# Prologue rework: first value projection run on unscaled activations, with the RMS row scale applied afterwards

A Trainium2 kernel in raw Bass, reviewed for correctness before it was run.

## The reference

~~~python
import jax, jax.numpy as jnp
from jax import lax
import numpy as np
D_MODEL = 2048
BATCH = 1
SEQ = 256
DEPTH = 1
DEC_BATCH = 8
DEC_SEQ = 4
PAST_LEN = 2048
PAGE_SIZE = 128
D_MIX = D_MODEL
D_CONV = D_MIX // 2
D_POOL = D_MIX - D_CONV
CONV_HEADS = 8
CONV_WIDTH = 31
POOL_WINDOWS = (2, 4, 8, 16)
N_POOL_GROUPS = len(POOL_WINDOWS)
POOL_GROUP_DIM = D_POOL // N_POOL_GROUPS
POOL_MAX_W = max(POOL_WINDOWS)
N_EXPERT_GROUPS = 4
EXPERTS_PER_GROUP = 8
N_EXPERTS = N_EXPERT_GROUPS * EXPERTS_PER_GROUP
TOP_K_IN_GROUP = 2
D_EXPERT = 512
PROJ_COLS = 2 * D_CONV + D_POOL
EPS = 1e-6
kernel_name = "hymba_conv_pool_hiermoe_step"
def rmsnorm(x, g):
    xf = x.astype(jnp.float32)
    y = xf * lax.rsqrt(jnp.mean(xf * xf, axis=-1, keepdims=True) + EPS)
    return (y * g.astype(jnp.float32)).astype(x.dtype)
def layernorm(x, g, b):
    xf = x.astype(jnp.float32)
    mu = jnp.mean(xf, axis=-1, keepdims=True)
    var = jnp.mean(jnp.square(xf - mu), axis=-1, keepdims=True)
    y = (xf - mu) * lax.rsqrt(var + EPS)
    return (y * g.astype(jnp.float32) + b.astype(jnp.float32)).astype(x.dtype)
def conv_mixer(v, gate, buf, w_dw, b_dw, ln_g, ln_b):
    a = v * jax.nn.sigmoid(gate)
    ext = jnp.concatenate([buf.astype(a.dtype), a], axis=1)
    y = lax.conv_general_dilated(
        ext, w_dw[:, None, :], window_strides=(1,), padding='VALID',
        dimension_numbers=('NWC', 'WIO', 'NWC'), feature_group_count=D_CONV)
    y = layernorm(y + b_dw, ln_g, ln_b)
    return jax.nn.silu(y), ext[:, -(CONV_WIDTH - 1):]
def pool_mixer(u, buf, pos0, w_pool, pool_scale):
    B, T, _ = u.shape
    P = POOL_MAX_W - 1
    ext = jnp.concatenate([buf.astype(u.dtype), u], axis=1)
    c = jnp.cumsum(ext.astype(jnp.float32), axis=1)
    c = jnp.pad(c, ((0, 0), (1, 0), (0, 0)))
    pos = pos0 + jnp.arange(T, dtype=jnp.float32)
    means = []
    for g, w in enumerate(POOL_WINDOWS):
        sl = slice(g * POOL_GROUP_DIM, (g + 1) * POOL_GROUP_DIM)
        s = c[:, P + 1:P + 1 + T, sl] - c[:, P + 1 - w:P + 1 - w + T, sl]
        cnt = jnp.minimum(pos + 1.0, float(w))
        means.append(s / cnt[None, :, None])
    mean = jnp.concatenate(means, axis=-1)
    s = (mean - u.astype(jnp.float32)).astype(u.dtype)
    s = s.reshape(B, T, N_POOL_GROUPS, POOL_GROUP_DIM)
    out = jnp.einsum('btgc,gcd->btgd', s, w_pool).reshape(B, T, D_POOL) * pool_scale
    return out, ext[:, -P:]
def hier_moe(h, w_rg, b_rg, w_re, b_re, w_gate, w_up, w_down):
    B, T, D = h.shape
    hf = h.reshape(-1, D)
    N = hf.shape[0]
    glog = (hf @ w_rg).astype(jnp.float32) + b_rg.astype(jnp.float32)
    gprob = jax.nn.softmax(glog, axis=-1)
    g_sel = jnp.argmax(glog, axis=-1)
    p_g = jnp.take_along_axis(gprob, g_sel[:, None], axis=-1)
    elog = ((hf @ w_re).astype(jnp.float32) + b_re.astype(jnp.float32)).reshape(N, N_EXPERT_GROUPS, EXPERTS_PER_GROUP)
    elog_sel = jnp.take_along_axis(elog, g_sel[:, None, None], axis=1)[:, 0]
    top_v, top_i = lax.top_k(elog_sel, TOP_K_IN_GROUP)
    w_top = jax.nn.softmax(top_v, axis=-1) * p_g
    expert_id = g_sel[:, None] * EXPERTS_PER_GROUP + top_i
    gates = jnp.sum(jax.nn.one_hot(expert_id, N_EXPERTS, dtype=jnp.float32) * w_top[..., None], axis=1)
    y = jnp.zeros((N, D), jnp.float32)
    for e in range(N_EXPERTS):
        a = jax.nn.silu(hf @ w_gate[e]) * (hf @ w_up[e])
        y = y + gates[:, e:e + 1] * (a @ w_down[e]).astype(jnp.float32)
    return y.astype(h.dtype).reshape(B, T, D)
def layer(x, pos0, conv_buf, pool_buf, g_mix, w_in, w_dw, b_dw, ln_g, ln_b, w_pool, pool_scale, w_out,
          g_ffn, w_rg, b_rg, w_re, b_re, w_gate, w_up, w_down):
    h = rmsnorm(x, g_mix)
    p = h @ w_in
    v, gate, u = p[..., :D_CONV], p[..., D_CONV:2 * D_CONV], p[..., 2 * D_CONV:]
    yc, new_conv = conv_mixer(v, gate, conv_buf, w_dw, b_dw, ln_g, ln_b)
    yp, new_pool = pool_mixer(u, pool_buf, pos0, w_pool, pool_scale)
    x = x + jnp.concatenate([yc, yp], axis=-1) @ w_out
    x = x + hier_moe(rmsnorm(x, g_ffn), w_rg, b_rg, w_re, b_re, w_gate, w_up, w_down)
    return x, new_conv, new_pool
def setup_inputs(seed: int = 0) -> dict:
    key = jax.random.key(seed)
    ks = jax.random.split(key, 24)
    f = jnp.float32
    nrm = lambda k, shape, s: jax.random.normal(k, shape, f) * s
    return {
        "x_prompt": nrm(ks[0], (BATCH, SEQ, D_MODEL), 1.0),
        "x_sample": nrm(ks[1], (DEC_BATCH, DEC_SEQ, D_MODEL), 1.0),
        "state_conv": nrm(ks[2], (DEPTH, DEC_BATCH, CONV_WIDTH - 1, D_CONV), 0.5),
        "state_pool": nrm(ks[3], (DEPTH, DEC_BATCH, POOL_MAX_W - 1, D_POOL), 1.0),
        "g_mix": 1.0 + nrm(ks[4], (DEPTH, D_MODEL), 0.02),
        "w_in": nrm(ks[5], (DEPTH, D_MODEL, PROJ_COLS), D_MODEL ** -0.5),
        "w_dw": nrm(ks[6], (DEPTH, CONV_WIDTH, D_CONV), CONV_WIDTH ** -0.5),
        "b_dw": nrm(ks[7], (DEPTH, D_CONV), 0.02),
        "ln_g": 1.0 + nrm(ks[8], (DEPTH, D_CONV), 0.02),
        "ln_b": nrm(ks[9], (DEPTH, D_CONV), 0.02),
        "w_pool": nrm(ks[10], (DEPTH, N_POOL_GROUPS, POOL_GROUP_DIM, POOL_GROUP_DIM), POOL_GROUP_DIM ** -0.5),
        "pool_scale": 1.0 + nrm(ks[11], (DEPTH, D_POOL), 0.1),
        "w_out": nrm(ks[12], (DEPTH, D_MIX, D_MODEL), 0.5 * D_MIX ** -0.5),
        "g_ffn": 1.0 + nrm(ks[13], (DEPTH, D_MODEL), 0.02),
        "w_rg": nrm(ks[14], (DEPTH, D_MODEL, N_EXPERT_GROUPS), D_MODEL ** -0.5),
        "b_rg": nrm(ks[15], (DEPTH, N_EXPERT_GROUPS), 0.01),
        "w_re": nrm(ks[16], (DEPTH, D_MODEL, N_EXPERTS), D_MODEL ** -0.5),
        "b_re": nrm(ks[17], (DEPTH, N_EXPERTS), 0.01),
        "w_gate": nrm(ks[18], (DEPTH, N_EXPERTS, D_MODEL, D_EXPERT), D_MODEL ** -0.5),
        "w_up": nrm(ks[19], (DEPTH, N_EXPERTS, D_MODEL, D_EXPERT), D_MODEL ** -0.5),
        "w_down": nrm(ks[20], (DEPTH, N_EXPERTS, D_EXPERT, D_MODEL), D_EXPERT ** -0.5),
        "g_final": 1.0 + nrm(ks[21], (D_MODEL,), 0.02),
    }
def reference(x_prompt, x_sample, state_conv, state_pool, g_mix, w_in, w_dw, b_dw, ln_g, ln_b, w_pool,
              pool_scale, w_out, g_ffn, w_rg, b_rg, w_re, b_re, w_gate, w_up, w_down, g_final):
    xp, xs = x_prompt, x_sample
    conv_p, conv_s, pool_p, pool_s = [], [], [], []
    for l in range(DEPTH):
        wl = (g_mix[l], w_in[l], w_dw[l], b_dw[l], ln_g[l], ln_b[l], w_pool[l], pool_scale[l], w_out[l],
              g_ffn[l], w_rg[l], b_rg[l], w_re[l], b_re[l], w_gate[l], w_up[l], w_down[l])
        zc = jnp.zeros((xp.shape[0], CONV_WIDTH - 1, D_CONV), xp.dtype)
        zp = jnp.zeros((xp.shape[0], POOL_MAX_W - 1, D_POOL), xp.dtype)
        xp, ncp, npp = layer(xp, 0, zc, zp, *wl)
        xs, ncs, nps = layer(xs, PAST_LEN, state_conv[l], state_pool[l], *wl)
        conv_p.append(ncp); conv_s.append(ncs); pool_p.append(npp); pool_s.append(nps)
    y_prompt = rmsnorm(xp, g_final)
    y_sample = rmsnorm(xs, g_final)
    return (y_prompt, y_sample, jnp.stack(conv_p), jnp.stack(conv_s), jnp.stack(pool_p), jnp.stack(pool_s))
_drawn_inputs = setup_inputs
def setup_inputs(seed=0):
    import zlib
    import numpy as np
    out = dict(_drawn_inputs(seed))
    spreads = {}
    factors = {'ln_g': 3.552, 'b_rg': 68.228, 'g_final': 21.127, 'ln_b': 10.268, 'b_re': 6.452}
    for name, (base, spread) in spreads.items():
        noise = np.random.default_rng([zlib.crc32(name.encode()), seed]).standard_normal(out[name].shape)
        drawn = base * np.exp(spread * noise) if base else spread * noise
        out[name] = __import__('jax').numpy.asarray(drawn.astype(out[name].dtype))
    for name, factor in factors.items():
        out[name] = (out[name] * factor).astype(out[name].dtype)
    return out
~~~

## The kernel before

This version passed the check below.

Parts that the change does not touch are left out, as marked.

~~~python
import concourse.bass as bass
from concourse import mybir
from contextlib import ExitStack
F32 = mybir.dt.float32
I32 = mybir.dt.int32
ALU = mybir.AluOpType
ACT = mybir.ActivationFunctionType
AXX = mybir.AxisListType.X
P = 128
D = 2048
KT = D // P
SEQ, NSEQ, SLEN = 256, 8, 4
NS = NSEQ * SLEN
NTOK = SEQ + NS
TS = (128, 128, 32)
T0 = (0, 128, 256)
TT = len(TS)
LANDING = (2, 0, 1)
assert sum(TS) == NTOK and T0[2] == SEQ and TS[2] == NS
QC = D // 4
CT = 8
DC = CT * P
W, HC = 31, 30
PERC = 2 * W + 4
HP = 15
AEXT = HC + NTOK
ULINE = HP + SEQ + NSEQ * (HP + SLEN)
SM0 = HP + SEQ
NE, NG, EG = 32, 4, 8
FE = 512
NR = NG + NE
EPS = 1e-6
BIG = 1e30
BLK = 64
CAP = 64
OVP = (2 * NTOK // CAP + 1) // 2
PAIRS = NE // 2
NBLK = 2 * (PAIRS + OVP)
PAD = 4096
AWAKE_START = (7, 4, 2)
AWAKE_SCALE = 8
HISTB = (4, 6, 7, 5, 4, 6)
AWAKE_ROUTE = (4, 2)
ROWB = (2, 3, 4, 0, 1)
SELB = (0, 1, 7, 0)
PARTB = ((0, 1, 6, 7), (4, 5, 2, 3))
GU_WORDS = KT * 2 * FE
WD_WORDS = (FE // P) * D
O_HT = 0
O_UL = O_HT + KT * NTOK
O_HIST = O_UL + CT * ULINE
O_ST = O_HIST + CT * NSEQ * HC
O_PROW = O_ST + CT * NTOK
O_AW = O_PROW + DC
O_HW = O_AW + 2 * AEXT
O_ACC = O_HW + 2 * NSEQ * (HC + SLEN)
O_VW = O_ACC + 2 * NTOK
O_SG = O_VW + 2 * NTOK
assert O_SG + 2 * NTOK <= GU_WORDS and CT * NTOK <= GU_WORDS - O_AW
O_MIX = GU_WORDS
O_WDR = O_MIX + CT * NTOK
O_WS = O_HIST
assert 4 * ULINE <= CT * NSEQ * HC
O_YC = O_MIX + KT * NTOK
O_AK = O_YC + CT * NTOK
AK = HC + NS
UK = HP + NS
O_UK = O_AK + CT * AK
assert 3 * TT * P <= 4 * NTOK and 4 * TT * NBLK <= KT * NR and D // 2 <= 4 * NTOK
assert D <= CT * NTOK and O_YC <= GU_WORDS + 3 * D
assert O_UK + CT * UK <= GU_WORDS + WD_WORDS
WSLOT = KT * 2 * P
# ... lines 73 to 87 left out
def hybrid_decoder_step(nc, x_prompt, x_sample, state_conv, state_pool, g_mix, w_in, w_dw, b_dw, ln_g, ln_b,
# ... lines 89 to 91 left out
    with ctx:
        def sb(name, shape, dt=F32):
            return ctx.enter_context(nc.sbuf_tensor(name, shape, dt))
        def sem(name):
            return ctx.enter_context(nc.semaphore(name))
        yexp_dram = nc.dram_tensor("expert_rows", [NTOK * 4, D // 2], F32).ap()
# ... lines 98 to 165 left out
        dst_i = sb("dst_i", [P, NBLK], I32)
        cur_d = sb("cur_d", [P, 2], I32)
        half = sb("half", [P, 1])
        x1q = sb("x1q", [P, QC])
        cdst = sb("cdst", [P, 2, TT])
        ecmp = sb("ecmp", [P, 2 * OVP, NE])
        eid = sb("eid", [P, 2 * OVP, 1])
        eid_i = sb("eid_i", [P, 2 * OVP + 1], I32)
        ps = [ctx.enter_context(nc.psum_tensor(f"bank{b}", [P, 512], F32)) for b in range(8)]
        def words(t, off, n, parts=P):
            return t[0:parts, off:off + n]
        def dyn(t, off, n, parts=P):
            return t[0:parts, bass.DynSlice(off, n)]
        nmean, lnv, lnr, lnt = (words(lns, a * NTOK, NTOK) for a in range(4))
        ylast = words(lns, 0, D // 2)
        hT = words(arena, O_HT, KT * NTOK).rearrange("p (k t) -> p k t", k=KT)
        uline = words(arena, O_UL, CT * ULINE).rearrange("p (j t) -> p j t", j=CT)
        crow = words(arena, O_ST, 2 * DC, 120).rearrange("p (a c) -> p a c", a=2)
        prow = words(arena, O_PROW, DC, 120)
        prod = ysb[:, :, :].rearrange("p s f -> p (s f)")[:, 0:2 * NS * W].rearrange("p (c t w) -> p c t w", c=2, t=NS)
        sT = words(arena, O_ST, CT * NTOK).rearrange("p (j t) -> p j t", j=CT)
        aw = words(arena, O_AW, 2 * AEXT).rearrange("p (c t) -> p c t", c=2)
        hw = words(arena, O_HW, 2 * NSEQ * (HC + SLEN)).rearrange("p (c s t) -> p c s t", c=2, s=NSEQ)
        acc = words(arena, O_ACC, 2 * NTOK).rearrange("p (c t) -> p c t", c=2)
        vw = words(arena, O_VW, 2 * NTOK).rearrange("p (c t) -> p c t", c=2)
        sg = words(arena, O_SG, 2 * NTOK).rearrange("p (c t) -> p c t", c=2)
        sqw = words(arena, O_AW, CT * NTOK).rearrange("p (j t) -> p j t", j=CT)
        mixT = words(arena, O_MIX, KT * NTOK).rearrange("p (k t) -> p k t", k=KT)
        ws = words(arena, O_WS, 4 * ULINE).rearrange("p (a j t) -> p a j t", a=2, j=2)
        yc = words(arena, O_YC, CT * NTOK).rearrange("p (j t) -> p j t", j=CT)
        ak = words(arena, O_AK, CT * AK).rearrange("p (j t) -> p j t", j=CT)
        uk = words(arena, O_UK, CT * UK).rearrange("p (j t) -> p j t", j=CT)
# ... lines 198 to 201 left out
        wgu_first = words(stage, D, D).rearrange("p (g k f) -> p g k f", g=2, k=2)
        wsl = [words(stage, a * WSLOT, WSLOT).rearrange("p (k c) -> p k c", k=KT) for a in range(2)]
        xgT = words(stage, 0, D).rearrange("p (k s) -> p k s", k=KT)
        xTk = xT[:, :].rearrange("p (k t) -> p k t", k=KT)
        x1p = x1r[:, :, :].rearrange("r t (k p) -> r t p k", k=KT)
        gfin = words(arena, 10 * 1024, D)
        gfq = words(arena, 12 * 1024, QC)
# ... lines 209 to 213 left out
        wdr = words(arena, O_WDR, DC, W)
        diag = words(x1w, 0, TT * P).rearrange("p (t c) -> p t c", t=TT)
        ohw = words(x1w, 0, 2 * TT * P).rearrange("p (c s) -> p c s", c=2 * TT)
        hot = words(x1w, 2 * TT * P, TT * P).rearrange("p (t s) -> p t s", t=TT)
# ... lines 218 to 288 left out
        wd_used = sem("wd_used")
        pvT_ready = sem("pvT_ready")
        xT_ready = sem("xT_ready")
        wdT_ready = sem("wdT_ready")
        hist_ready = sem("hist_ready")
        v_evac = sem("v_evac")
        g_evac = sem("g_evac")
        u_evac = [sem("u_evac0"), sem("u_evac1")]
# ... lines 297 to 301 left out
        wp_ready = sem("wp_ready")
        mix_ready = sem("mix_ready")
        row_evac = sem("row_evac")
        x1_squared = sem("x1_squared")
        sq_added = sem("sq_added")
        norm_mm = sem("norm_mm")
        exp_done = sem("exp_done")
        sl_ready = sem("sl_ready")
        aT_ready = sem("aT_ready")
        y0_ready = sem("y0_ready")
        act_chain = sem("act_chain")
        dve_chain = sem("dve_chain")
        conv_chain = sem("conv_chain")
        diag_ready = sem("diag_ready")
        hT_ready = sem("hT_ready")
        glu_ready = sem("glu_ready")
        centred = sem("centred")
        half_sum = sem("half_sum")
        sum_ready = sem("sum_ready")
        half_sq = sem("half_sq")
        var_ready = sem("var_ready")
        yn_ready = sem("yn_ready")
        wrs_ready = sem("wrs_ready")
        x1_ready = [sem("x1_ready0"), sem("x1_ready1")]
        act_in = sem("act_in")
        pick_ready = sem("pick_ready")
        oh_ready = sem("oh_ready")
        over_ready = sem("over_ready")
        dst_ready = sem("dst_ready")
        hot_ready = sem("hot_ready")
        key_ready = sem("key_ready")
# ... lines 333 to 354 left out
        COL = 2 * P
        @block.sync
        def _(sp):
            sp.dma_start(x1r[0:NS, 2, :], xs_rows).then_inc(x_in[2], 16)
            for t in range(2):
                sp.dma_start(x1r[:, t, :], x_prompt[0, T0[t]:T0[t] + P, :]).then_inc(x_in[t], 16)
            sp.dma_start(wsl[0][:, 0:KT // 2, :], win[:, 0:KT // 2, 0:COL]).then_inc(half_in, 16)
            sp.dma_start(wsl[0][:, KT // 2:KT, :], win[:, KT // 2:KT, 0:COL]).then_inc(slot_in[0], 16)
            sp.dma_start(wsl[1], win[:, :, DC:DC + COL]).then_inc(slot_in[1], 16)
            with sp.Fori(1, 4) as g:
                for a in range(2):
                    sp.wait_ge(vg_mm, 4 * g + 2 * a - 2)
                    sp.dma_start(wsl[a], win[:, :, bass.DynSlice(g * COL + a * DC, COL)]).then_inc(slot_in[a], 16)
            for c in range(4):
                sp.wait_ge(vg_mm if c < 2 else u_mm, 14 + 2 * c if c < 2 else 2 * c - 2)
                sp.dma_start(wsl[c % 2], win[:, :, 2 * DC + (3 - c) * COL:2 * DC + (4 - c) * COL]).then_inc(slot_in[c % 2], 16)
            sp.wait_ge(u_mm, 6)
            sp.dma_start(wsl[0][:, 0:CT, :], wpool).then_inc(slot_in[0], 16)
            def load_gu(e, c, g, s=0):
                k = 2 if s == 1 and c == 0 else 8 * c
# ... lines 375 to 386 left out
            for c in range(8):
# ... lines 388 to 391 left out
                else:
                    sp.wait_ge(o_mm, 2 * c - 2)
                sp.dma_start(wsl[(c + 1) % 2], wout[:, :, c * COL:(c + 1) * COL]).then_inc(slot_in[(c + 1) % 2], 16)
                if c == 1:
                    sp.wait_ge(st_out, 16 * 4)
# ... lines 397 to 455 left out
            for t in range(2):
                for c in range(2):
                    sp.dma_start(yg[:, t, c, :], by_token[T0[t]:T0[t] + P, c * D:(c + 1) * D]).then_inc(yg_in[t][c], 16)
            sp.wait_ge(gu_used, 4 * NE)
            for c in range(2):
                sp.dma_start(yq[:, c, :], by_token[SEQ:NTOK, c * D:(c + 1) * D].rearrange("t (q d) -> q t d", q=4)).then_inc(yq_in[c], 16)
            sp.wait_ge(yq_in[1], 16)
            sp.dma_start(gfin, g_final[None, :].to_broadcast([P, D])).then_inc(gfin_in, 16)
            sp.dma_start(gfq, g_final.rearrange("(q o d) -> q o d", q=4, o=1).to_broadcast([4, NS, QC])).then_inc(gfin_in, 16)
            sp.wait_ge(out_ready, 1)
            sp.dma_start(y_prompt[0, 0:P, :], yg[:, 0, 0, :]).then_inc(fin_out, 16)
            for c in range(2):
                sp.wait_ge(out_ready, 2 + c)
                sp.dma_start(y_prompt[0, P:SEQ, c * (D // 2):(c + 1) * (D // 2)],
                             yg[:, 1, 0, c * (D // 2):(c + 1) * (D // 2)]).then_inc(fin_out, 16)
            sp.wait_ge(out_ready, 4)
            sp.dma_start(y_sample.rearrange("b t (q d) -> q (b t) d", q=4), yq[:, 0, :]).then_inc(fin_out, 16)
            sp.wait_ge(fin_out, 16 * 4)
        @block.tensor
        def _(pe):
            def stay_awake(n, bank=1):
                for _ in range(n):
                    pe.matmul(ps[bank][:, 0:P], ones[:, :], ones[:, :], start=True, stop=True)
            pe.wait_ge(const_ready, 2)
            for i, t in enumerate(LANDING):
                stay_awake(AWAKE_START[i], 6)
                pe.wait_ge(x_in[t], 16)
                n = TS[t]
                for b in range(4):
                    if i:
                        pe.wait_ge(xT_ready, 4 * (i - 1) + b + 1)
                    for k in range(4 * b, 4 * b + 4):
                        last = pe.transpose(ps[b][:, (k % 4) * n:(k % 4 + 1) * n], x1r[0:n, t, k * P:(k + 1) * P], ident[0:n, 0:n])
                    last.then_inc(xT_mm, 1)
            pe.wait_ge(pv_in, 16 * 6)
            pe.transpose(ps[7][:, 0:64], pv[:, :], ident[0:64, 0:64]).then_inc(pvT_mm, 1)
            stay_awake(AWAKE_SCALE, 6)
            pe.wait_ge(diag_ready, 1)
            for t in range(TT):
                last = pe.matmul(ps[4][:, T0[t]:T0[t] + TS[t]], ones[0:TS[t], :], diag[0:TS[t], t, 0:TS[t]], start=True, stop=True)
            last.then_inc(rbc_mm, 1)
            def taps_and_states():
                pe.wait_ge(wdr_in, 16)
                for j in range(CT):
                    last = pe.transpose(ps[5][:, 32 * j:32 * j + W], wdr[:, j * P:(j + 1) * P], ident[0:W, 0:W])
                last.then_inc(wdT_mm, 1)
                pe.wait_ge(st_in, 16 * 3)
                for b in range(4):
                    if b == 3:
                        pe.wait_ge(wdT_ready, 1)
                    for j in (2 * b, 2 * b + 1):
                        for a in range(2):
                            o = (j % 2) * 240 + a * 120
                            last = pe.transpose(ps[HISTB[b]][:, o:o + 120], crow[:, a, j * P:(j + 1) * P], ident[0:120, 0:120])
                    last.then_inc(hist_mm, 1)
                for b in range(2):
                    pe.wait_ge(hist_ready, b + 1)
                    for j in range(4 * b, 4 * b + 4):
                        o = (j % 4) * 120
                        last = pe.transpose(ps[HISTB[4 + b]][:, o:o + 120], prow[:, j * P:(j + 1) * P], ident[0:120, 0:120])
                    last.then_inc(hist_mm, 1)
            def dense(bank, a, cc, rhs, order=range(KT), late=None, each=None, between=None):
                for n, k in enumerate(order):
                    if each:
                        pe.wait_ge(each, k + 1)
                    if late and n == KT // 2:
                        pe.wait_ge(*late)
                    if between and n == KT // 2:
                        between()
                    last = pe.matmul(ps[bank][:, 0:NTOK], wsl[a][:, k, cc * P:(cc + 1) * P], rhs[:, k, :],
                                     start=(n == 0), stop=(n == KT - 1))
                return last
            pe.wait_ge(half_in, 16)
            for cc in range(2):
                dense(cc, 0, cc, hT, late=(slot_in[0], 16) if cc == 0 else None, each=hT_ready if cc == 0 else None).then_inc(vg_mm, 1)
            taps_and_states()
            pe.wait_ge(slot_in[1], 16)
            for cc in range(2):
                dense(2 + cc, 1, cc, hT).then_inc(vg_mm, 1)
            pe.wait_ge(v_evac, 2)
            with pe.Fori(1, 4) as g:
                for a in range(2):
                    pe.wait_ge(slot_in[a], 16 * g + 16)
                    if a:
                        pe.wait_ge(v_evac, 2 * g + 1)
                    for cc in range(2):
                        dense(2 * a + cc, a, cc, hT).then_inc(vg_mm, 1)
                pe.wait_ge(v_evac, 2 * g + 2)
            def channel_sum(bank, parts):
                for j in range(2):
                    last = pe.matmul(ps[bank][:, 0:NTOK], ones[:, :], parts[:, j, :], start=(j == 0), stop=(j == 1))
                return last
            def pool_inputs(m):
                c, r = m % 2, m // 2
                pe.wait_ge(slot_in[c], 16 * (5 + r))
                if r == 0:
                    pe.wait_ge(v_evac if c == 0 else g_evac, CT)
                else:
                    pe.wait_ge(u_evac[c], 2)
                for cc in range(2):
                    if m == 3 and cc == 1:
                        pe.wait_ge(sq_ready, 1)
                        channel_sum(5, sqw[:, 0:2, :]).then_inc(sumsq_mm, 1)
                    dense(2 * c + cc, c, cc, hT, between=sum_of_channels if m == 2 and cc == 1 else None).then_inc(u_mm, 1)
            def sum_of_channels():
                pe.wait_ge(sum_ready, 1)
# ... lines 562 to 572 left out
            for b in range(2):
                for j in range(4 * b, 4 * b + 4):
                    last = pe.transpose(ps[2 + b][0:UK, (j % 4) * P:(j % 4 + 1) * P], uk[:, j, :], ident[:, :])
                last.then_inc(st_mm, 1)
            pe.wait_ge(slot_in[0], 16 * 7)
            pe.wait_ge(nmean_ready, 1)
            pe.wait_ge(var_ready, 1)
# ... lines 580 to 595 left out
            for i in range(6):
                pooled(i)
            pe.wait_ge(slot_in[1], 16 * 7)
            out_half(0, 0)
            pooled(6)
# ... lines 601 to 628 left out
            for n in range(KT):
                a = 1 - n % 4 // 2
                if n % 2 == 0:
                    pe.wait_ge(slot_in[a], 16 * (n // 4) + (16 * 7 if a else 16 * 8))
                if n >= 2:
                    pe.wait_ge(x1_ready[n % 2], n // 2)
# ... lines 635 to 638 left out
                elif n > 1:
                    dense(n % 2, a, n % 2, mixT, between=first_squares if n == KT - 1 else None).then_inc(o_mm, 1)
                if n >= 2 and n % 2 == 0:
                    router(n // 2 - 1)
# ... lines 643 to 645 left out
            square_sums((sq_pair[1][:, 1, :],))
            pe.matmul(ps[7][:, 0:TT], zero[:, :], ones[:, 0:TT], start=False, stop=True).then_inc(norm_mm, 1)
            token_rows(1)
            token_rows(2)
            pe.wait_ge(both_ready, 1)
            pe.wait_ge(logT_ready, 1)
            for t in range(TT):
# ... lines 653 to 670 left out
            pe.wait_ge(row_evac, 4 * TT)
            pe.wait_ge(rest_zero, 2)
            def select(m, b):
                if b == 0:
# ... lines 675 to 681 left out
                last.then_inc(xgT_mm, 1)
            def pair(i, first=False, ahead=True, last=False):
                for s in range(2):
                    n = 2 * i + s
# ... lines 686 to 759 left out
            for t in range(2):
# ... lines 761 to 764 left out
                for m in range(2):
                    for h in range(2 * t):
                        d0 = 1024 * h + 512 * m
                        pe.matmul(ps[PARTB[t][2 * m + h]][:, :], ident[:, :], yg[:, t, 1, d0:d0 + 512], start=True, stop=False)
                    pe.wait_ge((y0_ready, y1_ready)[m], NE)
                    for h in range(2):
                        pe.matmul(ps[PARTB[t][2 * m + h]][:, :], lastT[BLK * h:BLK * (h + 1), T0[t]:T0[t] + P],
                                  ylast[BLK * h:BLK * (h + 1), 512 * m:512 * (m + 1)], start=(t == 0), stop=True).then_inc(part_mm, 1)
            pe.wait_ge(yq_in[1], 16)
            pe.wait_ge(part_added, 1)
            pe.matmul(ps[0][:, :], ident[:, :], yq[:, 1, :], start=True, stop=False)
            for m in range(2):
                ins = pe.matmul(ps[0][:, :], lastP[:, m, :], ylast[:, 512 * m:512 * (m + 1)], start=False, stop=(m == 1))
            ins.then_inc(part_mm, 1)
            pe.wait_ge(token_ready, 1)
            pe.wait_ge(squared2, 1)
            pe.wait_ge(part_added, 2)
            pe.matmul(ps[1][:, 0:TT], same_token[:, :], ssb[:, :], start=True, stop=True).then_inc(total_mm, 1)
        @block.scalar
        def _(act):
            vecs = ((g_mix, 0, 16), (g_ffn, 16, 32), (b_dw, 32, 40), (ln_g, 40, 48), (ln_b, 48, 56), (pool_scale, 56, 64))
            for v, a, b in vecs:
                act.dma_start(pv[a:b, :], v[0].rearrange("(j p) -> j p", p=P)).then_inc(pv_in, 16)
            act.wait_ge(const_ready, 2)
            act.activation(ssp[:, 0:1], ones[:, 0:1], ACT.Sqrt)
            for i, t in enumerate(LANDING):
                for b in range(4):
                    act.wait_ge(xT_mm, 4 * i + b + 1)
                    act.copy(xTk[:, 4 * b:4 * b + 4, T0[t]:T0[t] + TS[t]],
                             ps[b][:, 0:4 * TS[t]].rearrange("p (k t) -> p k t", k=4)).then_inc(xT_ready, 1)
            act.wait_ge(act_in, 1)
            act.activation(sq[:, :], va[:, :], ACT.Sqrt).then_inc(sqrt_done, 1)
            act.wait_ge(pvT_mm, 1)
            act.copy(pvT[:, :], ps[7][:, 0:64]).then_inc(pvT_ready, 1)
            def values(g):
                for cc in range(2):
                    act.wait_ge(vg_mm, 4 * g + cc + 1)
                    act.copy(vw[:, cc, :], ps[cc][:, 0:NTOK]).then_inc(v_evac, 1)
            def gates(g):
                for cc in range(2):
                    act.wait_ge(vg_mm, 4 * g + cc + 3)
                    act.activation(sg[:, cc, :], ps[2 + cc][:, 0:NTOK], ACT.Sigmoid).then_inc(g_evac, 1)
                act.wait_ge(glu_ready, 2 * g + 2)
            values(0)
            act.wait_ge(wdT_mm, 1)
            act.copy(wdT3[:, :, 0:W], ps[5][:, 0:256].rearrange("p (j w) -> p j w", j=CT)[:, :, 0:W]).then_inc(wdT_ready, 1)
            act.wait_ge(pvT_ready, 1)
            act.copy(wdT3[:, :, W:32].rearrange("p j o -> p (j o)"), pbd).then_inc(wdT_ready, 1)
            for b in range(4):
                act.wait_ge(hist_mm, b + 1)
                act.copy(words(arena, O_HIST + 480 * b, 480), ps[HISTB[b]][:, 0:480]).then_inc(hist_ready, 1)
            for b in range(2):
                act.wait_ge(hist_mm, 5 + b)
                for j in range(4):
                    dst = uline[:, 4 * b + j, SM0:ULINE].rearrange("p (s t) -> p s t", s=NSEQ)[:, :, 0:HP]
                    last = act.copy(dst, ps[HISTB[4 + b]][:, 120 * j:120 * (j + 1)].rearrange("p (s t) -> p s t", s=NSEQ))
                last.then_inc(hist_ready, 1)
            gates(0)
            with act.Fori(1, 4) as g:
                values(g)
                gates(g)
            def pool_line(n):
                c, j = n % 4, CT - 2 - 2 * (n // 2) + n % 2
                act.wait_ge(u_mm, n + 1)
                act.copy(uline[:, j, HP:SM0], ps[c][:, 0:SEQ])
                act.copy(uk[:, j, :], ps[c][:, SEQ - HP:NTOK])
                act.copy(uline[:, j, SM0:ULINE].rearrange("p (s t) -> p s t", s=NSEQ)[:, :, HP:HP + SLEN],
                         ps[c][:, SEQ:NTOK].rearrange("p (s t) -> p s t", s=NSEQ)).then_inc(u_evac[c // 2], 1)
            def pooled(i):
# ... lines 834 to 842 left out
            act.wait_ge(centred, 1)
            act.activation(words(arena, O_AW, CT * NTOK), words(arena, O_YC, CT * NTOK), ACT.Square).then_inc(squared, 1)
            pool_line(5)
            act.activation(preload[:, :], ones[:, 0:1], ACT.Sqrt)
# ... lines 847 to 858 left out
            for n, (b, r) in enumerate(((6, AK), (7, AK), (2, UK), (3, UK))):
                act.wait_ge(st_mm, n + 1)
                act.copy(strow[0:r, n // 2, (n % 2) * 512:(n % 2 + 1) * 512], ps[b][0:r, :]).then_inc(st_ready, 1)
            act.wait_ge(st_ready, 4)
            act.dma_start(conv_p[0, 0], strow[0:HC, 0, :]).then_inc(st_out, 16)
# ... lines 864 to 867 left out
            def token_square(n, j0, j1):
                for j in range(j0, j1):
                    act.wait_ge(x1_ready[j], n + 1)
                if n >= 2:
                    act.wait_ge(sq_added, n - 1)
                act.activation(sq_pair[n % 2][:, j0:j1, :], xTk[:, 2 * n + j0:2 * n + j1, :], ACT.Square).then_inc(x1_squared, 1)
            def token_rows(i):
                o, t = i // TT, i % TT
                act.wait_ge(row_mm, i + 1)
                act.copy(x1p[0:TS[t], t, 32 * o:32 * o + 32, :],
                         ps[ROWB[i % len(ROWB)]][0:TS[t], :].rearrange("r (p k) -> r p k", k=KT)).then_inc(row_evac, 1)
            for n in range(KT // 2 - 1):
                token_square(n, 0, 2)
# ... lines 881 to 892 left out
            for q in range(4):
                act.copy(x1q[NS * q:NS * (q + 1), :].rearrange("r (p k) -> r p k", k=KT), x1p[0:NS, 2, 32 * q:32 * (q + 1), :]).then_inc(x1q_ready, 1)
            def pair(i, first=False, last=False):
                for s in range(2):
# ... lines 897 to 901 left out
                    act.wait_ge(at_mm, n + 1)
                    act.copy(aT[:, :], ps[6][:, 0:256]).then_inc(aT_ready, 1)
                    if first and s == 0:
                        act.wait_ge(dst_ready, 2)
# ... lines 906 to 911 left out
                    else:
                        act.wait_ge(wd_used, 4 * n + 4)
                        act.activation(ysb[:, s, 0:512], ps[2][:, :], ACT.Copy, scale=dyn(wslot, n, 1)).then_inc(y0_ready, 1)
            pair(0, first=True)
            with act.Fori(1, PAIRS - 1) as i:
                pair(i)
            act.wait_ge(over_ready, 1)
            n_over = act.value_load(eid_i[0:1, 2 * OVP:2 * OVP + 1], min_val=0, max_val=2 * OVP)
            pair(PAIRS - 1, last=True)
            with act.If(n_over > 0):
                with act.Fori(0, OVP) as j:
                    pair(PAIRS + j)
            act.activation(preload[:, :], ones[:, 0:1], ACT.Sqrt).then_inc(act_over, 1)
            act.copy(x1n.rearrange("r (p k) -> r p k", k=KT), x1p[:, 1, :, :]).then_inc(x1n_ready, 1)
            def root(n, a, b):
                act.wait_ge(act_in, 5 + n)
                act.activation(sq[:, a:b], va[:, a:b], ACT.Sqrt).then_inc(sqrt_done, 1)
            for t in range(2):
                for c, to in ((0, ss), (1, ssp)):
                    act.wait_ge(part_added, 4 * t + 4 if c else 4 * t + 3)
                    act.activation(yg[:, t, 1, c * (D // 2):(c + 1) * (D // 2)], yg[:, t, 0, c * (D // 2):(c + 1) * (D // 2)],
                                   ACT.Square, accum_out=to[:, t:t + 1]).then_inc(act_chain, 1)
                if t == 0:
                    root(0, 0, 1)
            act.wait_ge(part_added, 9)
            act.activation(yq[:, 1, :], yq[:, 0, :], ACT.Square, accum_out=ssb[:, 2:3]).then_inc(squared2, 1)
            root(1, 1, 3)
        @block.vector
        def _(dve):
            ch = Chain(dve, dve_chain)
            link = ch.link
            def rsqrt(v, root, r, tmp, n):
                dve.wait_ge(sqrt_done, n)
                link(dve.reciprocal(r, root))
                link(dve.tensor_tensor(tmp, r, r, ALU.mult))
                link(dve.scalar_tensor_tensor(out=tmp, in0=tmp, scalar=-0.5, in1=v, op0=ALU.mult, op1=ALU.mult))
                link(dve.scalar_tensor_tensor(out=r, in0=tmp, scalar=1.5, in1=r, op0=ALU.add, op1=ALU.mult))
            for a, b in ((NS, 2 * NS), (2 * NS, P)):
                dve.memset(x1r[a:b, 2, :], 0.0).then_inc(rest_zero, 1)
            link(dve.memset(ss[:, :], 0.0))
            for t in LANDING:
                dve.wait_ge(x_in[t], 16)
                n = TS[t]
                link(dve.tensor_tensor_reduce(out=words(arena, O_MIX, D, n), in0=x1r[0:n, t, 0:D], in1=x1r[0:n, t, 0:D],
                                              scale=1.0, scalar=0.0, op0=ALU.mult, op1=ALU.add, accum_out=ss[0:n, t:t + 1]))
            dve.tensor_scalar(va[:, :], ss[:, :], 1.0 / D, EPS, ALU.mult, ALU.add).then_inc(act_in, 1)
            dve.wait_ge(act_in, 1)
            rsqrt(va[:, :], sq[:, :], rs[:, :], tn[:, :], 1)
            dve.wait_ge(const_ready, 1)
            for t in range(TT):
                last = dve.tensor_scalar(diag[0:TS[t], t, 0:TS[t]], ident[0:TS[t], 0:TS[t]], rs[0:TS[t], t:t + 1], None, ALU.mult)
            last.then_inc(diag_ready, 1)
            dve.wait_ge(pvT_ready, 1)
            dve.wait_ge(rbc_mm, 1)
            for k in range(KT):
                if k % 4 == 0:
                    dve.wait_ge(xT_ready, 4 * (TT - 1) + k // 4 + 1)
                dve.scalar_tensor_tensor(out=hT[:, k, :], in0=xTk[:, k, :], scalar=pgm[:, k:k + 1], in1=ps[4][:, 0:NTOK],
                                         op0=ALU.mult, op1=ALU.mult).then_inc(hT_ready, 1)
            dve.tensor_tensor(both[:, :], ident[:, 0:NR], ident[:, BLK:BLK + NR], ALU.add).then_inc(both_ready, 1)
            with dve.Fori(0, 4) as g:
                for cc in range(2):
                    dve.wait_ge(g_evac, 2 * g + cc + 1)
                    dve.tensor_tensor(aw[:, cc, HC:AEXT], vw[:, cc, :], sg[:, cc, :], ALU.mult).then_inc(glu_ready, 1)
                dve.wait_ge(glu_ready, 2 * g + 2)
                dve.wait_ge(work_ready, g + 1)
                for w in range(W):
                    for cc in range(2):
                        src, dst = aw[:, cc, w:w + SEQ], acc[:, cc, 0:SEQ]
                        fin = dyn(arena, O_YC + (2 * g + cc) * NTOK, SEQ)
                        if w == 0:
                            ins = dve.tensor_scalar(dst, src, wdw[:, cc, 0:1], wdw[:, cc, W:W + 1], ALU.mult, ALU.add)
                        else:
                            dve.wait_ge(conv_chain, PERC * g + 2 * w + cc - 1)
                            ins = dve.scalar_tensor_tensor(out=(fin if w == W - 1 else dst), in0=src, scalar=wdw[:, cc, w:w + 1],
                                                           in1=dst, op0=ALU.mult, op1=ALU.add)
                        ins.then_inc(conv_chain, 1)
                dve.wait_ge(prod_ready, 2 * g + 2)
                for cc in range(2):
                    dve.tensor_reduce(acc[:, cc, SEQ:NTOK], prod[:, cc, :, :], AXX, ALU.add).then_inc(conv_chain, 1)
                for cc in range(2):
                    dve.wait_ge(conv_chain, PERC * g + 2 * W + cc + 1)
                    dve.tensor_scalar(dyn(arena, O_YC + (2 * g + cc) * NTOK + SEQ, NS), acc[:, cc, SEQ:NTOK],
                                      wdw[:, cc, W:W + 1], None, ALU.add).then_inc(conv_chain, 1)
                dve.wait_ge(conv_chain, PERC * g + PERC)
# ... lines 997 to 1024 left out
            for n in range(KT):
                dve.wait_ge(o_mm, n + 1)
                dve.tensor_tensor(xTk[:, n, :], ps[n % 2][:, 0:NTOK], xTk[:, n, :], ALU.add).then_inc(x1_ready[n % 2], 1)
                if n >= 4 and n % 2 == 0:
                    add_squares(n // 2 - 1)
            dve.wait_ge(router_mm, 1)
            dve.tensor_copy(logT, ps[5][0:BLK + NR, 0:NTOK]).then_inc(logT_ready, 1)
            dve.wait_ge(norm_mm, 1)
            dve.tensor_scalar(va[:, :], ps[7][:, 0:TT], 1.0 / D, EPS, ALU.mult, ALU.add).then_inc(act_in, 1)
# ... lines 1034 to 1049 left out
            iota32 = iof[:, None, 0:NE].to_broadcast([P, TT, NE])
            def first(onehot, values, top, tmp, n, iota, mark=ALU.is_equal):
                link(dve.tensor_tensor(tmp, values, over(top, n), ALU.is_equal))
                link(dve.scalar_tensor_tensor(out=tmp, in0=tmp, scalar=-64.0, in1=iota, op0=ALU.mult, op1=ALU.add))
# ... lines 1054 to 1127 left out
            def results_table():
# ... lines 1129 to 1147 left out
                dve.wait_ge(tab_mm, 1)
                dve.tensor_copy(wslot[:, :], ps[7][:, BLK:BLK + NBLK]).then_inc(dst_ready, 1)
                dve.tensor_scalar(dst_i[:, :], ps[7][:, 0:NBLK], half[:, :], float(PAD), ALU.add, ALU.add).then_inc(dst_ready, 1)
            def rest_of_routing():
# ... lines 1152 to 1178 left out
            def last_one_hot():
# ... lines 1180 to 1183 left out
                link(dve.tensor_tensor(last_hot[0][:, :, 0:BLK], last_hot[0][:, :, 0:BLK], last_hot[1][:, :, 0:BLK], ALU.add))
                dve.tensor_copy(last_hot[0][:, :, BLK:P], last_hot[0][:, :, 0:BLK]).then_inc(last_ready, 1)
                link(dve.memset(lastP, 0.0))
            def pair(i, first=False, ahead=True, last=False):
                for s in range(2):
                    n = 2 * i + s
# ... lines 1190 to 1256 left out
        def _(pool):
# ... lines 1258 to 1264 left out
            link(pool.memset(lg[:, :, :], 0.0))
            pool.memset(ones[:, :], 1.0).then_inc(const_ready, 1)
            link(pool.memset(aw[:, :, 0:HC], 0.0))
            link(pool.memset(uline[:, :, 0:HP], 0.0))
# ... lines 1269 to 1283 left out
            pool.sem_inc(const_ready, 1)
            pool.wait_ge(slot_in[0], 16)
            pool.dma_start(wdr, w_dw[0]).then_inc(wdr_in, 16)
            srow = state_conv[0].rearrange("s t c -> (s t) c")
            for a in range(2):
                pool.dma_start(crow[:, a, :], srow[120 * a:120 * (a + 1), :]).then_inc(st_in, 16)
            pool.dma_start(prow, state_pool[0].rearrange("s t c -> (s t) c")).then_inc(st_in, 16)
            pool.wait_ge(slot_in[1], 16)
            pool.dma_start(wr3[:, :, 0:NG], w_rg[0].rearrange("(k p) c -> p k c", p=P)).then_inc(wr_in, 16)
            pool.dma_start(wr3[:, :, NG:NR], w_re[0].rearrange("(k p) c -> p k c", p=P)).then_inc(wr_in, 16)
            pool.dma_start(bias[:, 0:NG], b_rg[0:1, :].to_broadcast([P, NG])).then_inc(bias_in, 16)
            pool.dma_start(bias[:, NG:NR], b_re[0:1, :].to_broadcast([P, NE])).then_inc(bias_in, 16)
            pool.dma_start(gfp[:, :], g_ffn[0].rearrange("(p k) -> p k", p=P)).then_inc(gfp_in, 16)
            pool.dma_start(conv_s[0, :, 0:HC - SLEN, :], state_conv[0, :, SLEN:HC, :]).then_inc(old_out, 16)
# ... lines 1298 to 1342 left out
            def scatter(i, last=False, over=False):
                for s in range(2):
# ... lines 1345 to 1349 left out
                    if not (isinstance(i, int) and i == 0):
                        pool.wait_ge(y_out[s], 16 * i - 16 * (s if over else 0))
                    pool.sem_inc(ysb_free[s], 1)
                    if isinstance(i, int) and i == 0:
# ... lines 1354 to 1373 left out
_INS = ["x_prompt", "x_sample", "state_conv", "state_pool", "g_mix", "w_in", "w_dw", "b_dw", "ln_g", "ln_b", "w_pool",
        "pool_scale", "w_out", "g_ffn", "w_rg", "b_rg", "w_re", "b_re", "w_gate", "w_up", "w_down", "g_final"]
_OUTS = [(1, SEQ, D), (NSEQ, SLEN, D), (1, 1, HC, DC), (1, NSEQ, HC, DC), (1, 1, HP, DC), (1, NSEQ, HP, DC)]
def kernel(**inputs):
# ... lines 1378 to 1383 left out
    for name in _INS:
        a = _np.ascontiguousarray(inputs[name])
        arrays[f"in_{name}_dram"] = a
        args.append(nc.dram_tensor(f"in_{name}_dram", a.shape, _mybir.dt.from_np(a.dtype), kind="ExternalInput").ap())
    for i, shape in enumerate(_OUTS):
        args.append(nc.dram_tensor(f"out_{i}_dram", shape, _mybir.dt.float32, kind="ExternalOutput").ap())
# ... lines 1390 to 1393 left out
~~~

## The change

The first two value matmul groups no longer need the RMS statistics for their inputs. VectorE forms `xg` (the transposed input times `g_mix`), TensorE multiplies it by the first weight slot, and VectorE applies the per-token scale `rbc` when it evacuates the two value banks. The scale-broadcast matmuls are tucked into the middle of the second value group. `hT` is then formed from `xg` and `rbc` for the gates and all later groups, so TensorE fills with real work the time it used to spend on warm-up matmuls.

~~~diff
--- before.py
+++ after.py
@@ -37,9 +37,8 @@
 PAIRS = NE // 2
 NBLK = 2 * (PAIRS + OVP)
 PAD = 4096
 AWAKE_START = (7, 4, 2)
-AWAKE_SCALE = 8
 HISTB = (4, 6, 7, 5, 4, 6)
 AWAKE_ROUTE = (4, 2)
 ROWB = (2, 3, 4, 0, 1)
 SELB = (0, 1, 7, 0)
@@ -177,8 +176,10 @@
         def dyn(t, off, n, parts=P):
             return t[0:parts, bass.DynSlice(off, n)]
         nmean, lnv, lnr, lnt = (words(lns, a * NTOK, NTOK) for a in range(4))
         ylast = words(lns, 0, D // 2)
+        xg = [words(arena, o, CT * NTOK).rearrange("p (k t) -> p k t", k=CT) for o in (O_MIX, O_YC)]
+        rbc = words(lns, 0, NTOK)
         hT = words(arena, O_HT, KT * NTOK).rearrange("p (k t) -> p k t", k=KT)
         uline = words(arena, O_UL, CT * ULINE).rearrange("p (j t) -> p j t", j=CT)
         crow = words(arena, O_ST, 2 * DC, 120).rearrange("p (a c) -> p a c", a=2)
         prow = words(arena, O_PROW, DC, 120)
@@ -313,8 +314,10 @@
         dve_chain = sem("dve_chain")
         conv_chain = sem("conv_chain")
         diag_ready = sem("diag_ready")
         hT_ready = sem("hT_ready")
+        xg_ready = sem("xg_ready")
+        rbc_ready = sem("rbc_ready")
         glu_ready = sem("glu_ready")
         centred = sem("centred")
         half_sum = sem("half_sum")
         sum_ready = sem("sum_ready")
@@ -478,29 +481,42 @@
                     pe.matmul(ps[bank][:, 0:P], ones[:, :], ones[:, :], start=True, stop=True)
             pe.wait_ge(const_ready, 2)
             for i, t in enumerate(LANDING):
                 stay_awake(AWAKE_START[i], 6)
+                if i == TT - 1:
+                    pe.wait_ge(pv_in, 16 * 6)
+                    pe.transpose(ps[7][:, 0:64], pv[:, :], ident[0:64, 0:64]).then_inc(pvT_mm, 1)
                 pe.wait_ge(x_in[t], 16)
                 n = TS[t]
                 for b in range(4):
                     if i:
                         pe.wait_ge(xT_ready, 4 * (i - 1) + b + 1)
                     for k in range(4 * b, 4 * b + 4):
                         last = pe.transpose(ps[b][:, (k % 4) * n:(k % 4 + 1) * n], x1r[0:n, t, k * P:(k + 1) * P], ident[0:n, 0:n])
                     last.then_inc(xT_mm, 1)
-            pe.wait_ge(pv_in, 16 * 6)
-            pe.transpose(ps[7][:, 0:64], pv[:, :], ident[0:64, 0:64]).then_inc(pvT_mm, 1)
-            stay_awake(AWAKE_SCALE, 6)
-            pe.wait_ge(diag_ready, 1)
-            for t in range(TT):
-                last = pe.matmul(ps[4][:, T0[t]:T0[t] + TS[t]], ones[0:TS[t], :], diag[0:TS[t], t, 0:TS[t]], start=True, stop=True)
-            last.then_inc(rbc_mm, 1)
+            def scale_rows():
+                pe.wait_ge(diag_ready, 1)
+                for t in range(TT):
+                    last = pe.matmul(ps[4][:, T0[t]:T0[t] + TS[t]], ones[0:TS[t], :], diag[0:TS[t], t, 0:TS[t]], start=True, stop=True)
+                last.then_inc(rbc_mm, 1)
+            def values_unscaled(cc, between):
+                for k in range(KT):
+                    if cc == 0:
+                        pe.wait_ge(xg_ready, k + 1)
+                        if k == KT // 2:
+                            pe.wait_ge(slot_in[0], 16)
+                    if between and k == KT // 2:
+                        between()
+                    last = pe.matmul(ps[cc][:, 0:NTOK], wsl[0][:, k, cc * P:(cc + 1) * P], xg[k // CT][:, k % CT, :],
+                                     start=(k == 0), stop=(k == KT - 1))
+                return last
             def taps_and_states():
                 pe.wait_ge(wdr_in, 16)
                 for j in range(CT):
                     last = pe.transpose(ps[5][:, 32 * j:32 * j + W], wdr[:, j * P:(j + 1) * P], ident[0:W, 0:W])
                 last.then_inc(wdT_mm, 1)
                 pe.wait_ge(st_in, 16 * 3)
+                pe.wait_ge(rbc_ready, 1)
                 for b in range(4):
                     if b == 3:
                         pe.wait_ge(wdT_ready, 1)
                     for j in (2 * b, 2 * b + 1):
@@ -526,13 +542,13 @@
                                      start=(n == 0), stop=(n == KT - 1))
                 return last
             pe.wait_ge(half_in, 16)
             for cc in range(2):
-                dense(cc, 0, cc, hT, late=(slot_in[0], 16) if cc == 0 else None, each=hT_ready if cc == 0 else None).then_inc(vg_mm, 1)
+                values_unscaled(cc, scale_rows if cc else None).then_inc(vg_mm, 1)
             taps_and_states()
             pe.wait_ge(slot_in[1], 16)
             for cc in range(2):
-                dense(2 + cc, 1, cc, hT).then_inc(vg_mm, 1)
+                dense(2 + cc, 1, cc, hT, each=hT_ready if cc == 0 else None).then_inc(vg_mm, 1)
             pe.wait_ge(v_evac, 2)
             with pe.Fori(1, 4) as g:
                 for a in range(2):
                     pe.wait_ge(slot_in[a], 16 * g + 16)
@@ -787,16 +803,19 @@
                 act.dma_start(pv[a:b, :], v[0].rearrange("(j p) -> j p", p=P)).then_inc(pv_in, 16)
             act.wait_ge(const_ready, 2)
             act.activation(ssp[:, 0:1], ones[:, 0:1], ACT.Sqrt)
             for i, t in enumerate(LANDING):
+                if i == TT - 1:
+                    act.wait_ge(pvT_mm, 1)
+                    act.copy(pvT[:, :], ps[7][:, 0:64]).then_inc(pvT_ready, 1)
                 for b in range(4):
                     act.wait_ge(xT_mm, 4 * i + b + 1)
                     act.copy(xTk[:, 4 * b:4 * b + 4, T0[t]:T0[t] + TS[t]],
                              ps[b][:, 0:4 * TS[t]].rearrange("p (k t) -> p k t", k=4)).then_inc(xT_ready, 1)
             act.wait_ge(act_in, 1)
             act.activation(sq[:, :], va[:, :], ACT.Sqrt).then_inc(sqrt_done, 1)
-            act.wait_ge(pvT_mm, 1)
-            act.copy(pvT[:, :], ps[7][:, 0:64]).then_inc(pvT_ready, 1)
+            act.wait_ge(rbc_mm, 1)
+            act.copy(rbc, ps[4][:, 0:NTOK]).then_inc(rbc_ready, 1)
             def values(g):
                 for cc in range(2):
                     act.wait_ge(vg_mm, 4 * g + cc + 1)
                     act.copy(vw[:, cc, :], ps[cc][:, 0:NTOK]).then_inc(v_evac, 1)
@@ -804,9 +823,8 @@
                 for cc in range(2):
                     act.wait_ge(vg_mm, 4 * g + cc + 3)
                     act.activation(sg[:, cc, :], ps[2 + cc][:, 0:NTOK], ACT.Sigmoid).then_inc(g_evac, 1)
                 act.wait_ge(glu_ready, 2 * g + 2)
-            values(0)
             act.wait_ge(wdT_mm, 1)
             act.copy(wdT3[:, :, 0:W], ps[5][:, 0:256].rearrange("p (j w) -> p j w", j=CT)[:, :, 0:W]).then_inc(wdT_ready, 1)
             act.wait_ge(pvT_ready, 1)
             act.copy(wdT3[:, :, W:32].rearrange("p j o -> p (j o)"), pbd).then_inc(wdT_ready, 1)
@@ -945,34 +963,42 @@
                 link(dve.reciprocal(r, root))
                 link(dve.tensor_tensor(tmp, r, r, ALU.mult))
                 link(dve.scalar_tensor_tensor(out=tmp, in0=tmp, scalar=-0.5, in1=v, op0=ALU.mult, op1=ALU.mult))
                 link(dve.scalar_tensor_tensor(out=r, in0=tmp, scalar=1.5, in1=r, op0=ALU.add, op1=ALU.mult))
-            for a, b in ((NS, 2 * NS), (2 * NS, P)):
-                dve.memset(x1r[a:b, 2, :], 0.0).then_inc(rest_zero, 1)
             link(dve.memset(ss[:, :], 0.0))
-            for t in LANDING:
+            def square_sum(t):
                 dve.wait_ge(x_in[t], 16)
                 n = TS[t]
-                link(dve.tensor_tensor_reduce(out=words(arena, O_MIX, D, n), in0=x1r[0:n, t, 0:D], in1=x1r[0:n, t, 0:D],
+                link(dve.tensor_tensor_reduce(out=words(arena, O_HW, D, n), in0=x1r[0:n, t, 0:D], in1=x1r[0:n, t, 0:D],
                                               scale=1.0, scalar=0.0, op0=ALU.mult, op1=ALU.add, accum_out=ss[0:n, t:t + 1]))
+            for t in LANDING[:-1]:
+                square_sum(t)
+            dve.wait_ge(pvT_ready, 1)
+            for k in range(KT):
+                if k % 4 == 0:
+                    dve.wait_ge(xT_ready, 4 * (TT - 1) + k // 4 + 1)
+                dve.tensor_scalar(xg[k // CT][:, k % CT, :], xTk[:, k, :], pgm[:, k:k + 1], None, ALU.mult).then_inc(xg_ready, 1)
+            square_sum(LANDING[-1])
             dve.tensor_scalar(va[:, :], ss[:, :], 1.0 / D, EPS, ALU.mult, ALU.add).then_inc(act_in, 1)
             dve.wait_ge(act_in, 1)
             rsqrt(va[:, :], sq[:, :], rs[:, :], tn[:, :], 1)
             dve.wait_ge(const_ready, 1)
             for t in range(TT):
                 last = dve.tensor_scalar(diag[0:TS[t], t, 0:TS[t]], ident[0:TS[t], 0:TS[t]], rs[0:TS[t], t:t + 1], None, ALU.mult)
             last.then_inc(diag_ready, 1)
-            dve.wait_ge(pvT_ready, 1)
-            dve.wait_ge(rbc_mm, 1)
+            dve.wait_ge(rbc_ready, 1)
+            dve.wait_ge(xg_ready, KT)
             for k in range(KT):
-                if k % 4 == 0:
-                    dve.wait_ge(xT_ready, 4 * (TT - 1) + k // 4 + 1)
-                dve.scalar_tensor_tensor(out=hT[:, k, :], in0=xTk[:, k, :], scalar=pgm[:, k:k + 1], in1=ps[4][:, 0:NTOK],
-                                         op0=ALU.mult, op1=ALU.mult).then_inc(hT_ready, 1)
-            dve.tensor_tensor(both[:, :], ident[:, 0:NR], ident[:, BLK:BLK + NR], ALU.add).then_inc(both_ready, 1)
+                dve.tensor_tensor(hT[:, k, :], xg[k // CT][:, k % CT, :], rbc, ALU.mult).then_inc(hT_ready, 1)
+            for cc in range(2):
+                dve.wait_ge(vg_mm, cc + 1)
+                dve.tensor_tensor(vw[:, cc, :], ps[cc][:, 0:NTOK], rbc, ALU.mult).then_inc(v_evac, 1)
+            for a, b in ((NS, 2 * NS), (2 * NS, P)):
+                dve.memset(x1r[a:b, 2, :], 0.0).then_inc(rest_zero, 1)
             with dve.Fori(0, 4) as g:
                 for cc in range(2):
                     dve.wait_ge(g_evac, 2 * g + cc + 1)
+                    dve.wait_ge(v_evac, 2 * g + cc + 1)
                     dve.tensor_tensor(aw[:, cc, HC:AEXT], vw[:, cc, :], sg[:, cc, :], ALU.mult).then_inc(glu_ready, 1)
                 dve.wait_ge(glu_ready, 2 * g + 2)
                 dve.wait_ge(work_ready, g + 1)
                 for w in range(W):
~~~

## The check

The check is the build for the chip, then a run in the instruction-level simulator with its race detector on. The run must end, and the outputs must be finite and agree with the reference within bounds. The ways it can end:

A. it passes
B. a data race: two accesses to the same memory (SBUF, PSUM or DRAM) that nothing orders, a PSUM bank conflict among them
C. a semaphore race: a wait that different increments can meet, or an increment or clear that is not ordered with a wait and can change what the wait sees
D. deadlock or hang: instructions wait on each other for ever, whether the build finds the cycle, the simulator stops, or the run times out
E. NaN or inf turns up in an output or on the way
F. wrong values: finite, but they differ from the reference by more than the check allows
G. a read of memory that was never written or still holds another tile's data, or an access out of bounds
H. the build refuses the kernel: no space, an operand or instruction that the hardware rules do not allow, or a check of the builder such as low-precision accumulation
I. the chip stops the program with an error

## The review, before the run

**Arena overlap.** `O_MIX` = 16384, `O_WDR` = 18688 and `O_YC` = 20992. `xg[0]` covers 16384..18688 and ends where `wdr` begins. `xg[1]` covers 20992..23296 and ends at `O_AK`. The first convolution result lands on `xg[1]`, but VectorE has by then passed `dve.wait_ge(vg_mm, cc + 1)` for both groups. Its own `xg` reads are ordered through `hT_ready`, the gate matmuls and `g_evac`. Safe.

**Square-sum scratch.** It moved to `O_HW`, covering 13876..15924, over `hw`, `acc`, `vw` and part of `sg`. Each write is linked on `dve_chain`, so it finishes before `act_in`. ACT writes `sg` after that. The `hist_ready` chain also follows it, because `taps_and_states` now waits for `rbc_ready`. The left-out Pool code should write `hw` only after `hist_ready`. Low risk.

**`rbc` in `lns`.** ACT writes it and increments `rbc_ready`; VectorE waits for that and is the only reader. `nmean` reuses the words only after the convolution. Safe.

**PSUM banks.**
- Banks 0 to 3: ACT's last copies raise `xT_ready` to 9..12. VectorE waits for those before `xg_ready` 1, 5, 9 and 13, and TensorE waits for `xg_ready`. Safe.
- Bank 4: `pe.wait_ge(rbc_ready, 1)` precedes the `HISTB[0]` transposes, so ACT's read is finished.
- Bank 7: `pvT` is copied before `rbc_ready`, hence before the history transposes.
- `scale_rows` interrupts the open group in bank 1 but writes bank 4. Per the Trainium skill's PSUM page, a starting matmul clears written-bits only in its own bank, so bank 1's sum survives.
- Banks 0 and 1 are rewritten only after `pe.wait_ge(v_evac, 2)`.

**`v_evac` with two producers.** VectorE gives increments 1 and 2; ACT gives 3 to 8 for g = 1..3. ACT cannot start g = 1 before `glu_ready` 2 and `vg_mm` 5. VectorE's and TensorE's early waits come before those. No wait can be met by the wrong engine.

**Start-up progress.** TensorE's second value group waits for `diag_ready`. That needs `xg`, the last square sum, the root and `rsqrt`, none of which needs that group. ACT takes `pvT` before the third landing and TensorE issues that transpose before it waits for that landing. No cycle.

**Numerics.** The row scale commutes with the contraction over channels. Only g = 0 values use unscaled input, and they are multiplied by `rbc`; gates and g ≥ 1 use scaled `hT`. Fine.

**`rest_zero`.** The two memsets moved later but still give two increments; the visible wait is `pe.wait_ge(rest_zero, 2)`, much later. Fine.

**`both` / `both_ready`: least trust.** The old block ended with `dve.tensor_tensor(both[:, :], ident[:, 0:NR], ident[:, BLK:BLK + NR], ALU.add).then_inc(both_ready, 1)`. The change deletes this line with the old `hT` loop. No hunk adds it back.

The hunk offsets are consistent from first to last: the last starts 18 lines shifted and its counts are 34 and 42. So nothing was moved elsewhere in the diff. The consumer, `pe.wait_ge(both_ready, 1)` after `token_rows(2)`, is untouched.

The deleted line is the only producer shown, and a wait for 1 fits a single producer. Increments now total 0 against a wait for 1. TensorE stops before the per-tile routing matmuls that follow.

No later `row_evac`, selection or expert matmul appears. ACT, VectorE, Pool and the final output DMAs starve behind it. Were the wait also gone, `both` would be read unwritten, but the wait comes first. The only escape is a second producer in left-out code, which would have made the deleted line redundant.

Nothing checked before that point produces an earlier error.

Chances: A 2%, B 2%, C 1%, D 92%, E 0.5%, F 0.5%, G 1%, H 0.5%, I 0.5%.

Forecast: D

## The result

The version deadlocked.

~~~text
DeadlockException: Deadlock detected!
simulate(): machine quiescent with 18 timeline(s) still parked — deadlock:
  core 0 I-1256: parked on SemWait { wait: SyncWait { sync_type: semaphore, id: 166, ant_name: Some("both_ready"), wait_mode: sem_ge_imm, wait_value: Some(1), wait_reg: None }, receive_overhead_ns: 12 }
  core 0 I-125: parked on SemWait { wait: SyncWait { sync_type: semaphore, id: 163, ant_name: Some("row_mm"), wait_mode: sem_ge_imm, wait_value: Some(6), wait_reg: None }, receive_overhead_ns: 0 }
  core 0 I-2361: parked on SemWait { wait: SyncWait { sync_type: semaphore, id: 163, ant_name: Some("row_mm"), wait_mode: sem_ge_imm, wait_value: Some(4), wait_reg: None }, receive_overhead_ns: 8 }
  core 0 I-2363: parked on DeviceAcquire { device: Engine { engine: Activation, component: WAIT_STAGE }, role: OTHER, parts: DeviceParts { mask: 65535, mode: 0 } }
  core 0 I-2365: parked on DeviceAcquire { device: Engine { engine: Activation, component: WAIT_STAGE }, role: OTHER, parts: DeviceParts { mask: 65535, mode: 0 } }
  core 0 I-2367: parked on DeviceAcquire { device: Engine { engine: Activation, component: WAIT_STAGE }, role: OTHER, parts: DeviceParts { mask: 65535, mode: 0 } }
  core 0 I-2369: parked on DeviceAcquire { device: Engine { engine: Activation, component: WAIT_STAGE }, role: OTHER, parts: DeviceParts { mask: 65535, mode: 0 } }
  core 0 I-2371: parked on DeviceAcquire { device: Engine { engine: Activation, component: WAIT_STAGE }, role: OTHER, parts: DeviceParts { mask: 65535, mode: 0 } }
  core 0 I-2373: parked on DeviceAcquire { device: Engine { engine: Activation, component: WAIT_STAGE }, role: OTHER, parts: DeviceParts { mask: 65535, mode: 0 } }
  core 0 I-2375: parked on DeviceAcquire { device: Engine { engine: Activation, component: WAIT_STAGE }, role: OTHER, parts: DeviceParts { mask: 65535, mode: 0 } }
  core 0 I-2377: parked on DeviceAcquire { device: Engine { engine: Activation, component: WAIT_STAGE }, role: OTHER, parts: DeviceParts { mask: 65535, mode: 0 } }
  core 0 I-2383: parked on DeviceAcquire { device: Engine { engine: Activation, component: ISSUE_QUEUE }, role: OTHER, parts: DeviceParts { mask: 65535, mode: 0 } }
  core 0 I-3020: parked on SemWait { wait: SyncWait { sync_type: semaphore, id: 165, ant_name: Some("logit_mm"), wait_mode: sem_ge_imm, wait_value: Some(1), wait_reg: None }, receive_overhead_ns: 11 }
  core 0 I-3615: parked on SemWait { wait: SyncWait { sync_type: semaphore, id: 218, ant_name: Some("dst_ready"), wait_mode: sem_ge_imm, wait_value: Some(2), wait_reg: None }, receive_overhead_ns: 35 }
[cut]
~~~

## The repair

A later version passed the same check. Against the failing version:

~~~diff
--- before.py
+++ after.py
@@ -988,18 +988,19 @@
             dve.wait_ge(rbc_ready, 1)
             dve.wait_ge(xg_ready, KT)
             for k in range(KT):
                 dve.tensor_tensor(hT[:, k, :], xg[k // CT][:, k % CT, :], rbc, ALU.mult).then_inc(hT_ready, 1)
             for cc in range(2):
                 dve.wait_ge(vg_mm, cc + 1)
                 dve.tensor_tensor(vw[:, cc, :], ps[cc][:, 0:NTOK], rbc, ALU.mult).then_inc(v_evac, 1)
             for a, b in ((NS, 2 * NS), (2 * NS, P)):
                 dve.memset(x1r[a:b, 2, :], 0.0).then_inc(rest_zero, 1)
+            dve.tensor_tensor(both[:, :], ident[:, 0:NR], ident[:, BLK:BLK + NR], ALU.add).then_inc(both_ready, 1)
             with dve.Fori(0, 4) as g:
                 for cc in range(2):
                     dve.wait_ge(g_evac, 2 * g + cc + 1)
                     dve.wait_ge(v_evac, 2 * g + cc + 1)
                     dve.tensor_tensor(aw[:, cc, HC:AEXT], vw[:, cc, :], sg[:, cc, :], ALU.mult).then_inc(glu_ready, 1)
                 dve.wait_ge(glu_ready, 2 * g + 2)
                 dve.wait_ge(work_ready, g + 1)
                 for w in range(W):
                     for cc in range(2):
~~~

## Why

**The fault.** The change replaced the block that built `hT`. In the version before, that VectorE block ended with `dve.tensor_tensor(both[:, :], ident[:, 0:NR], ident[:, BLK:BLK + NR], ALU.add).then_inc(both_ready, 1)`. The diff removes that line along with the old loop and adds no other increment of `both_ready`. TensorE's `pe.wait_ge(both_ready, 1)` is not touched. The semaphore gets 0 increments against a wait for 1.

**Places in code order.** The waiter is TensorE, after `token_rows(1)` and `token_rows(2)` and before `pe.wait_ge(logT_ready, 1)` and the loop over `TT`. The missing producer belonged to VectorE, between the `hT` loop and `with dve.Fori(0, 4) as g:`. In the failing version VectorE passes that place without incrementing `both_ready`. The root is therefore a wait that nothing can meet. It is not a cycle of engines.

**How the message follows.**
- I-1256 is parked on `both_ready` with `wait_value: Some(1)`, which matches the TensorE wait.
- I-2361 is parked on `row_mm` at 4. ACT's `token_rows(i)` waits with `act.wait_ge(row_mm, i + 1)`, so 4 is i = 3. TensorE's calls for 1 and 2 stand before the blocked wait. If 0 was issued earlier and each call adds one, `row_mm` stands at 3. That fits, although TensorE's `token_rows` body is left out.
- The entries on `Activation` with `WAIT_STAGE` or `ISSUE_QUEUE` hold no semaphore wait. They fit ACT instructions held up behind the stalled one.
- `row_mm` at 6, `logit_mm` at 1 and `dst_ready` at 2 read as waits for later steps. The visible `dst_ready` increments come after `dve.wait_ge(tab_mm, 1)`, and `tab_mm` looks like a TensorE signal. That fits VectorE running dry behind TensorE, but the code that places those three waiters is left out.

**The repair.** It adds exactly one line: the deleted `both` add with its increment, after the two `rest_zero` memsets and before the `Fori`. This is a cure and does not merely silence the check. The line writes `both` and also signals it, so the wait is met by the data it was meant to guard. Deleting the wait instead would, by the code shown, have left `both` without any visible writer (not run).

VectorE reaches the new line after its start-up waits, the last of which are for `vg_mm` 1 and 2. It reads `ident`, which VectorE has already used for `diag`. TensorE's visible wait for the result comes after the output projection.

The rest of the change stays in the passing version: unscaled `xg`, `rbc` in `lns`, `scale_rows` inside the second value group, VectorE's share of `v_evac` and the moved memsets. None of it caused this failure.

**Not settled.** The runs do not show whether the line's exact position matters. By the code, right after the new `hT` loop should also serve (not run). The log is cut, so the full set of 18 parked timelines is not visible.

## On a chip

It would hang on a chip too: TensorE would wait for ever on a semaphore that no instruction increments. The code shows the missing increment, and the Trainium skill's page "Debugging Trainium Hangs" lists unsatisfiable semaphore waits as a cause of kernel hangs, which end in an execution timeout.

## The review in hindsight

The forecast of D was right, and the first parked entry names the semaphore the review named. The deciding step was to treat the removed lines as an inventory: "The change deletes this line with the old `hT` loop. No hunk adds it back." It then looked for the consumer outside the diff and counted: "Increments now total 0 against a wait for 1." It also said why the failure is a hang and not an unwritten read of `both`: "but the wait comes first."

One supporting argument is weaker than it sounds. "The hunk offsets are consistent from first to last" says nothing about lines after the last hunk. It was not needed, because the printed diff has no added line that increments `both_ready`.

The places it called safe, among them the arena overlap, the bank 1 group and the two producers of `v_evac`, are all unchanged in the version that passed.

## What to carry to other kernels

When a change rewrites or moves a block, list every `then_inc` on the removed lines and find its replacement on an added line. Pay most attention to a line at the block's edge that serves a much later phase, as `both_ready` did here. For any semaphore left without a producer, search the untouched code for its waits: a wait for 1 against 0 increments is a hang, and the other engines' parked waits may only be starving behind it.
